# A change to a kernel

A Trainium2 kernel in Tile. Each change is traced through the code before it is run; then its result is given, and at the end why.

## The inputs

From the reference program:

~~~python
D_MODEL = 2048
BATCH = 1
SEQ = 256
DEPTH = 1
HEAD_DIM = 128
ATTN_WIDTH = D_MODEL // 2
ATTN_HEADS = ATTN_WIDTH // HEAD_DIM
CONV_WIDTH = D_MODEL - ATTN_WIDTH
CONV_GROUPS = CONV_WIDTH // HEAD_DIM
MIX_WIDTH = ATTN_WIDTH + CONV_WIDTH
IN_WIDTH = 3 * ATTN_WIDTH + 2 * CONV_WIDTH
DILATED_PATTERNS = ((128, 1), (512, 4), (2048, 16))
CONV_KERNEL = 31
D_FF = 5632
ROPE_THETA = 10000.0
NORM_EPS = 1e-6
N_MOD = 9
MASK_VALUE = -1e30
kernel_name = "hybrid_dilated_attn_conformer_conv_macaron"
_first_inputs = setup_inputs
_narrow_inputs = setup_inputs
~~~

The reference program's inputs, by name, type and shape:

~~~text
x: float32 [1, 256, 2048]
c: float32 [1, 2048]
w_ada: float32 [1, 2048, 18432]
b_ada: float32 [1, 18432]
ffn1_pre_g: float32 [1, 2048]
ffn1_w_gate: float32 [1, 2048, 5632]
ffn1_w_up: float32 [1, 2048, 5632]
ffn1_w_down: float32 [1, 5632, 2048]
ffn1_post_g: float32 [1, 2048]
mix_pre_g: float32 [1, 2048]
w_in: float32 [1, 2048, 5120]
conv_w: float32 [1, 31, 1024]
conv_b: float32 [1, 1024]
conv_ln_g: float32 [1, 1024]
conv_ln_b: float32 [1, 1024]
attn_out_g: float32 [1, 1024]
conv_out_g: float32 [1, 1024]
w_out: float32 [1, 2048, 2048]
mix_post_g: float32 [1, 2048]
ffn2_pre_g: float32 [1, 2048]
ffn2_w_gate: float32 [1, 2048, 5632]
ffn2_w_up: float32 [1, 2048, 5632]
ffn2_w_down: float32 [1, 5632, 2048]
ffn2_post_g: float32 [1, 2048]
~~~

## The kernel

This version passes the check below.

~~~python
from contextlib import ExitStack
import numpy as np
import concourse.bass as bass
import concourse.tile as tile
from concourse import mybir
from concourse._compat import with_exitstack
F32 = mybir.dt.float32
F32R = mybir.dt.float32r
AF = mybir.ActivationFunctionType
ALU = mybir.AluOpType
AX = mybir.AxisListType
PSUM = bass.MemoryType.PSUM
P = 128
D = 2048
S = 256
NT = S // P
F = 5632
NK = D // P
BLK = 512
HD = 128
HEADS = 8
HB = 4
AW = 1024
CW = 1024
NCT = CW // P
TAPS = 31
PAD = TAPS // 2
EPS = 1e-6
CH = 2
MW = 1024
JF = 4
TAIL1 = 7
TAIL_AT1 = (("hh2", "hl2"), ("hh3", "hl3"), ("gs", "ac"))
HEAD1 = 8
HEAD_AT1 = (("ah0", "al0"), ("ah1", "al1"), ("ah2", "al2"), ("ah3", "al3"))
HEAD_AT2 = TAIL_AT2 = (("ah0", "ah1"), ("ah2", "ah3"), ("al2", "al3"), ("ah5", "al5"))
CRATE = 1.8
LRATE = 0.72
MRATE = 0.8
RD = 2
AD = 2
UD = 1
RAW = 7
HILO = 4
SLOT = -(-4 * (S + 2 * PAD) // 64) * 64
STAGES1 = ((0, 4), (4, 8), (8, 12), (12, 16))
STAGES2 = ((0, 4), (4, 10), (10, 16))
@with_exitstack
def encoder_layer(ctx, tc, a, consts, out):
    nc = tc.nc
    keep = ctx.enter_context(tc.tile_pool(name="keep", bufs=1))
    wpool = ctx.enter_context(tc.tile_pool(name="wpool", bufs=HILO))
    mpool = ctx.enter_context(tc.tile_pool(name="mpool", bufs=2))
    work = ctx.enter_context(tc.tile_pool(name="work", bufs=1))
    psum = ctx.enter_context(tc.tile_pool(name="psum", bufs=3 * NT, space=PSUM))
    tpsum = ctx.enter_context(tc.tile_pool(name="tpsum", bufs=2, space=PSUM))
    dram = ctx.enter_context(tc.tile_pool(name="dram", bufs=1, space=bass.MemoryType.DRAM))
    def f32(t):
        return t.bitcast(F32)
    def tr_ps(name):
        return tpsum.tile([P, 512], F32, tag="tr", name=name)
    def mm_ps(name):
        return [psum.tile([P, BLK], F32, tag="mm", name=f"{name}_t{t}") for t in range(NT)]
    def small(name, n, dt=F32):
        return work.tile([P, n], dt, tag="small", bufs=12, name=name)
    def junk(name):
        return work.tile([P, BLK], F32, tag="junk", name=name)
    lanes = []
    def lane(gen, rate):
        entry = [gen, rate, 0.0]
        lanes.append(entry)
        return entry
    def step(entry):
        try:
            next(entry[0])
        except StopIteration:
            lanes.remove(entry)
    later = []
    def defer(chunks, fn):
        later.append([chunks, fn])
    def tick():
        for entry in list(later):
            entry[0] -= 1
            if entry[0] <= 0:
                later.remove(entry)
                entry[1]()
        for entry in list(lanes):
            entry[2] += entry[1]
            while entry[2] >= 1.0 and entry in lanes:
                entry[2] -= 1.0
                step(entry)
    def drain(entry):
        while entry in lanes:
            step(entry)
    def drain_all():
        for entry in list(lanes):
            drain(entry)
    ident = keep.tile([P, P], F32, name="ident")
    crow = work.tile([NK, P], F32, tag="rows", name="crow")
    nc.scalar.dma_start(crow, a["c"].rearrange("o (j p) -> (o j) p", p=P))
    nc.scalar.dma_start(ident, consts["ident"])
    ones = keep.tile([P, P], F32, name="ones")
    nc.vector.memset(ones, 1.0)
    mhalf = keep.tile([P, 1], F32, name="mhalf")
    nc.vector.memset(mhalf, -0.5)
    cact = keep.tile([P, NK], F32, name="cact")
    ps = tr_ps("ps_c")
    nc.tensor.transpose(ps[:, :NK], crow, ident[:NK, :NK])
    nc.scalar.activation(cact, ps[:, :NK], AF.Silu)
    pcols = {}
    def load_cols(names, i):
        rows = work.tile([P, P], F32, tag="rows", name=f"rows{i}")
        at = 0
        for name in names:
            n = a[name].shape[1] // P
            nc.gpsimd.dma_start(rows[at:at + n, :], a[name].rearrange("o (j p) -> (o j) p", p=P))
            pcols[name] = (at, n, i)
            at += n
        prm = keep.tile([P, sum(a[n].shape[1] for n in names) // P], F32, name=f"prm{i}")
        ps = tr_ps(f"ps_prm{i}")
        nc.tensor.transpose(ps[:, :at], rows[:at, :], ident[:at, :at])
        nc.scalar.copy(prm[:, :at], ps[:, :at])
        pcols[i] = prm
    def pcol(name, j=None):
        o, n, i = pcols[name]
        prm = pcols[i]
        return prm[:, o:o + n] if j is None else prm[:, o + j:o + j + 1]
    x = keep.tile([P, NT, D], F32, name="x")
    w_ada = a["w_ada"]
    b_ada = a["b_ada"]
    def mod_sum(vs, c0, n):
        both = mpool.tile([P, MW], F32, tag="acc", name=f"acc{vs[0]}_{c0}")
        nc.gpsimd.memset(both, 0.0)
        accs = []
        for m, v in enumerate(vs):
            n0 = v * D + c0
            acc = both[:, m * n:(m + 1) * n]
            nc.gpsimd.dma_start(acc[0:1, :], b_ada[0:1, n0:n0 + n])
            accs.append(acc)
        kt = CH * BLK // n
        for j0 in range(0, NK, kt):
            ws = []
            for v in vs:
                n0 = v * D + c0
                raw = wpool.tile([P, CH, BLK], F32, tag="raw", bufs=RAW, name=f"ada{v}_{c0}_{j0}")
                w = raw.rearrange("p a b -> p (a b)").rearrange("p (j n) -> p j n", n=n)
                nc.sync.dma_start(w, w_ada[j0 * P:(j0 + kt) * P, n0:n0 + n].rearrange(
                    "(j p) n -> p j n", p=P))
                ws.append(w)
            for j in range(kt):
                for w, acc in zip(ws, accs):
                    tc.keep_in_program_order(nc.vector.scalar_tensor_tensor(
                        acc, w[:, j, :], cact[:, j0 + j:j0 + j + 1], acc,
                        op0=ALU.mult, op1=ALU.add))
            for v in vs:
                yield
        return accs
    def mod_cols(vs, dsts, c0, n):
        accs = yield from mod_sum(vs, c0, n)
        for v, dst, acc in zip(vs, dsts, accs):
            for m in range(0, n, BLK):
                nj = min(BLK, n - m) // P
                ps = tr_ps(f"psc{v}_{c0 + m}")
                for j in range(nj):
                    nc.tensor.transpose(ps[:, j * P:(j + 1) * P], acc[:, m + j * P:m + (j + 1) * P],
                                        ident)
                jk = junk(f"jc{v}_{c0 + m}")
                for j in range(nj):
                    d = (c0 + m) // P + j
                    nc.scalar.activation(jk[:, :P], ps[:, j * P:(j + 1) * P], AF.Copy,
                                         accum_out=dst[:, d:d + 1])
    def affine_tiles(i):
        return (keep.tile([P, NK], F32, name=f"A{i}"), keep.tile([P, NK], F32, name=f"B{i}"))
    def mod_affine(vsh, vsc, gname, A, B, c0, n):
        if 2 * n <= MW:
            yield from mod_cols((vsc, vsh), (A, B), c0, n)
        else:
            yield from mod_cols((vsc,), (A,), c0, n)
            yield from mod_cols((vsh,), (B,), c0, n)
        j0, j1 = c0 // P, (c0 + n) // P
        nc.vector.scalar_tensor_tensor(A[:, j0:j1], A[:, j0:j1], 1.0, pcol(gname)[:, j0:j1],
                                       op0=ALU.add, op1=ALU.mult)
    def mod_gate(v, gname, factor, gc):
        for c0 in range(0, D, MW):
            yield from mod_cols((v,), (gc,), c0, MW)
        nc.vector.scalar_tensor_tensor(gc, gc, factor, pcol(gname), op0=ALU.mult, op1=ALU.mult)
    def gate_tile(gc, i):
        G = [slot(f"a{p}4", [P, NT, BLK], f"G{i}{p}") for p in "hl"]
        ps = tr_ps(f"psg{i}")
        nc.tensor.transpose(ps[:NK, :P], gc, ident)
        rows = work.tile([P, P], F32, tag="rows", name=f"grow{i}")
        nc.scalar.copy(rows[:NK, :], ps[:NK, :P])
        line = dram.tile([1, D], F32, name=f"gline{i}")
        nc.gpsimd.dma_start(line.rearrange("o (j p) -> (o j) p", p=P), rows[:NK, :])
        for m, g in enumerate(G):
            nc.gpsimd.dma_start(g.rearrange("p a b -> p (a b)"),
                                line[0:1, m * MW:(m + 1) * MW].to_broadcast([P, MW]))
        return G
    def slot(tag, shape, name, dt=F32):
        n = int(np.prod(shape[1:]))
        t = work.tile([P, SLOT if tag in ("ah5", "al5") else 4 * S], dt, tag=tag, name=name)[:, :n]
        if len(shape) == 3:
            t = t.rearrange("p (a b) -> p a b", b=shape[2])
        elif len(shape) == 4:
            t = t.rearrange("p (a b c) -> p a b c", b=shape[2], c=shape[3])
        return t
    class Parts:
        def __init__(self, base, tag, slots):
            self.base, self.tag, self.hi, self.lo = base, tag, [], []
            for i in slots:
                self.add(i)
        def add(self, i):
            self.put(len(self.hi), f"{self.tag}h{i}", f"{self.tag}l{i}")
        def put(self, n, hi, lo):
            for parts, tag, p in ((self.hi, hi, "h"), (self.lo, lo, "l")):
                parts.extend([None] * (n + 1 - len(parts)))
                parts[n] = slot(tag, [P, 4, S], f"{self.base}{p}{n}", F32R)
        def h(self, k, n=1):
            return self.hi[k // 4][:, k % 4:k % 4 + n, :]
        def l(self, k, n=1):
            return self.lo[k // 4][:, k % 4:k % 4 + n, :]
    def wchunk(w, r0, kt, cols, name, at=None):
        raw = wpool.tile([P, CH, BLK], F32, tag="raw", bufs=RAW, name=f"raw_{name}")
        if at is None:
            hi = wpool.tile([P, CH, BLK], F32R, tag="hi", name=f"hi_{name}")
            lo = wpool.tile([P, CH, BLK], F32R, tag="lo", name=f"lo_{name}")
        else:
            hi = slot(at[0], [P, CH, BLK], f"hi_{name}", F32R)
            lo = slot(at[1], [P, CH, BLK], f"lo_{name}", F32R)
        r, h, l = raw[:, :kt, :], hi[:, :kt, :], lo[:, :kt, :]
        n = BLK // len(cols)
        for m, n0 in enumerate(cols):
            nc.sync.dma_start(r[:, :, m * n:(m + 1) * n],
                              w[r0:r0 + kt * P, n0:n0 + n].rearrange("(j p) n -> p j n", p=P))
        nc.scalar.copy(h, r)
        nc.vector.tensor_tensor(l, r, f32(h), op=ALU.subtract)
        return h, l
    class Group:
        def __init__(self, ps, xT, w, k0, nk, n0, name, first=True, last=True, kx=0):
            self.ps, self.xT, self.w, self.k0, self.nk, self.name = ps, xT, w, k0, nk, name
            self.cols = n0 if isinstance(n0, tuple) else (n0,)
            self.first, self.last, self.kx = first, last, kx
            self.chunks = -(-nk // CH)
        def load(self, c, at=None):
            kt = min(CH, self.nk - c * CH)
            return wchunk(self.w, (self.k0 + c * CH) * P, kt, self.cols, f"{self.name}_{c}", at)
        def products(self, c, t, hl):
            ts = slice(t * P, (t + 1) * P)
            o = self.ps[t]
            for j in range(min(CH, self.nk - c * CH)):
                k = c * CH + j
                xh = self.xT.h(self.kx + k)[:, 0, ts]
                xl = self.xT.l(self.kx + k)[:, 0, ts]
                h, l = hl[0][:, j, :], hl[1][:, j, :]
                nc.tensor.matmul(o, xh, h, start=self.first and k == 0, stop=False)
                nc.tensor.matmul(o, xh, l, start=False, stop=False)
                nc.tensor.matmul(o, xl, h, start=False, stop=self.last and k == self.nk - 1)
    def load_all(work, places=()):
        return [g.load(c, places[n] if n < len(places) else None) for n, (g, c) in enumerate(work)]
    def in_step(work, places=(), hls=None):
        if hls is None:
            hls = load_all(work, places)
        for t in range(NT):
            for (g, c), hl in zip(work, hls):
                g.products(c, t, hl)
        for _ in work:
            tick()
    def group(*args, tail=0, places=(), **kw):
        g = Group(*args, **kw)
        for c in range(g.chunks - tail):
            in_step([(g, c)])
        if tail:
            in_step([(g, c) for c in range(g.chunks - tail, g.chunks)], places)
    def square_sum(src, dst, name):
        nc.scalar.activation(junk(name)[:, :src.shape[-1]], src, AF.Square, accum_out=dst)
    def rstd_parts(ssp, n, name, act=False, keep_in=None):
        k = ssp.shape[-1]
        ms = small(f"s_{name}", 1)
        r = work.tile([P, 1], F32, tag=keep_in, bufs=NT, name=name) if keep_in else small(name, 1)
        if act:
            nc.scalar.activation(junk(f"j_{name}")[:, :k], ssp, AF.Copy, scale=1.0 / n, bias=EPS / k,
                                 accum_out=ms)
        else:
            nc.vector.tensor_reduce(ms, ssp, axis=AX.X, op=ALU.add)
            nc.vector.tensor_scalar(ms, ms, 1.0 / n, EPS, op0=ALU.mult, op1=ALU.add)
        nc.gpsimd.tensor_tensor(r, ms, mhalf, op=ALU.pow)
        return r
    def split_to(dst, k, n, src, ts=slice(0, S)):
        hi, lo = dst.h(k, n)[:, :, ts], dst.l(k, n)[:, :, ts]
        nc.scalar.copy(hi, src)
        nc.vector.tensor_tensor(lo, src, f32(hi), op=ALU.subtract)
    def pre_norm(hT, rs, A, B, j0, j1, i, t0=0, t1=NT):
        n = (t1 - t0) * P
        for j in range(j0, j1, 2):
            ps = tr_ps(f"pst{i}_{j}_{t0}")
            for t in range(t0, t1):
                xn = work.tile([P, 2 * P], F32, tag="xn", bufs=3, name=f"xn{i}_{j}_{t}")
                nc.vector.tensor_scalar(xn, x[:, t, j * P:(j + 2) * P], rs[t], None, op0=ALU.mult)
                for jj in range(2):
                    o = jj * S + (t - t0) * P
                    nc.tensor.transpose(ps[:, o:o + P], xn[:, jj * P:(jj + 1) * P], ident)
            hf = work.tile([P, 2, S], F32, tag="hf", bufs=2, name=f"hf{i}_{j}_{t0}")
            h = hf[:, :, :n]
            for jj in range(2):
                o = ps[:, jj * S:jj * S + n]
                nc.scalar.activation(h[:, jj, :], o, AF.Identity,
                                     bias=B[:, j + jj:j + jj + 1], scale=A[:, j + jj:j + jj + 1])
            split_to(hT, j, 2, h, slice(t0 * P, t1 * P))
    def transposed(src, ps, n=2):
        for jj in range(n):
            for t in range(NT):
                nc.tensor.transpose(ps[:, jj * S + t * P:jj * S + (t + 1) * P],
                                    src[:, t, jj * P:(jj + 1) * P], ident)
        return ps.rearrange("p (j s) -> p j s", s=S)
    def post_block(f, ssp, G, t, db):
        square_sum(f[db][:, t, :], ssp[:, t * 4 + db:t * 4 + db + 1], "jp")
        nc.vector.tensor_tensor(f[db][:, t, :], f[db][:, t, :], G[db // 2][:, db % 2, :],
                                op=ALU.mult)
    def f_tiles(i, tags=("fs0", "fs1", "fs2", "fs3")):
        return [slot(tag, [P, NT, BLK], f"f{i}_{db}") for db, tag in enumerate(tags)]
    def post_rstd(ssp, i, t):
        return rstd_parts(ssp[:, t * 4:(t + 1) * 4], D, f"pr{i}_{t}")
    def post_add(f, r, i, t):
        sx = small(f"sx{i}_{t}", 4)
        for db in range(4):
            xs = x[:, t, db * BLK:(db + 1) * BLK]
            nc.vector.scalar_tensor_tensor(xs, f[db][:, t, :], r, xs, op0=ALU.mult, op1=ALU.add)
            square_sum(xs, sx[:, db:db + 1], "jx")
        return rstd_parts(sx, D, f"r{i}_{t}", keep_in="rx")
    def next_norm(hT, f, ssp, A, B, j1, i, evict):
        evict(0)
        rs = [post_add(f, post_rstd(ssp, i, 0), i, 0)]
        pre_norm(hT, rs, A, B, 0, JF, i, 0, 1)
        evict(1)
        rs.append(post_add(f, post_rstd(ssp, i, 1), i, 1))
        pre_norm(hT, rs, A, B, JF, j1, i, 0, 1)
        pre_norm(hT, rs, A, B, 0, j1, i, 1, 2)
        return rs
    def act_out(aT, i, gs, pu, name):
        k0 = 4 * len(aT.hi)
        ac = work.tile([P, NT, BLK], F32, tag="ac", name=f"ac{name}")
        for t in range(NT):
            nc.vector.tensor_tensor(ac[:, t, :], pu[t], gs[:, t, :], op=ALU.mult)
        def turn(q):
            src = transposed(ac[:, :, q * 256:(q + 1) * 256], tr_ps(f"pa{name}_{q}"))
            split_to(aT, k0 + 2 * q, 2, src)
        aT.add(i)
        defer(AD, lambda: turn(0))
        defer(AD + 1, lambda: turn(1))
    def gs_tile(name):
        return work.tile([P, NT, BLK], F32, tag="gs", name=f"gs{name}")
    def ffn_up(aT, slot_i, hT, wg, wu, b, i):
        pg = mm_ps(f"pg{i}_{b}")
        group(pg, hT, wg, 0, NK, b * BLK, f"g{i}_{b}")
        gs = gs_tile(f"{i}_{b}")
        for t in range(NT):
            nc.scalar.activation(gs[:, t, :], pg[t], AF.Silu)
        pu = mm_ps(f"pu{i}_{b}")
        group(pu, hT, wu, 0, NK, b * BLK, f"u{i}_{b}")
        act_out(aT, slot_i, gs, pu, f"{i}_{b}")
    def ffn_down(f, aT, wd, ba, bb, th, G, ssp, i):
        for db in range(4):
            pd = mm_ps(f"pd{i}_{th}_{db}")
            group(pd, aT, wd, ba * 4, (bb - ba) * 4, db * BLK, f"d{i}_{th}_{db}",
                  tail=TAIL1 if th == 1 and db == 3 else 0, places=TAIL_AT1)
            def evict(t, db=db, pd=pd):
                if th == 0:
                    nc.scalar.copy(f[db][:, t, :], pd[t])
                else:
                    nc.vector.tensor_tensor(f[db][:, t, :], pd[t], f[db][:, t, :], op=ALU.add)
                    post_block(f, ssp, G, t, db)
            if th == 1 and db == 3:
                return evict
            for t in range(NT):
                evict(t)
    ROUNDS = ((0, 6, (0, 1, 2, 3, 4, 5)), (6, 11, (0, 1, 2, 3, 5)))
    def ffn_start(hT, wg, wu, i, stages, mods_of, norm_of, last_lane, begin=None):
        nb = ROUNDS[0][1]
        aT = Parts(f"a{i}_0", "a", ())
        sums = {}
        for b in range(nb):
            for n, w in enumerate("gu"):
                sums[w, b] = slot(f"a{'hl'[n]}{b}" if b < 4 else f"fs{2 * (b - 4) + n}",
                                  [P, NT, BLK], f"sum{w}{i}_{b}")
        def open_group(w, b, s, ka, kb, ps, first=True, last=True):
            wt = wg if w == "g" else wu
            return Group(ps, hT, wt, ka, kb - ka, b * BLK, f"{w}{i}_{b}_{s}_{ka}", kx=ka,
                         first=first, last=last)
        def run(g):
            for c in range(g.chunks):
                in_step([(g, c)])
        order = [(w, b) for b in range(nb) for w in "gu"]
        for s, (k0, k1) in enumerate(stages):
            begun, ahead = {}, 0
            if s == 0 and begin:
                begun, ahead = begin(open_group, run, order)
            nxt = None
            if s + 1 < len(stages):
                nxt = lane(mods_of(s + 1), 4 * (stages[s + 1][1] - k1) / (nb * (k1 - k0) - 2 - ahead))
            else:
                lane(*last_lane)
            for w, b in order:
                if nxt is not None and (w, b) == order[-1]:
                    drain(nxt)
                    norm_of(s + 1)
                ps, ka = begun.get((w, b), (None, k0))
                if ps is None:
                    ps = mm_ps(f"p{w}{i}_{b}_{s}")
                if ka < k1:
                    run(open_group(w, b, s, ka, k1, ps, first=ka == k0))
                dst = sums[w, b]
                for t in range(NT):
                    if s == 0:
                        nc.scalar.copy(dst[:, t, :], ps[t])
                    else:
                        nc.vector.tensor_tensor(dst[:, t, :], ps[t], dst[:, t, :], op=ALU.add)
                if s + 1 == len(stages):
                    if w == "g":
                        gs = gs_tile(f"{i}_{b}")
                        for t in range(NT):
                            nc.scalar.activation(gs[:, t, :], dst[:, t, :], AF.Silu)
                    else:
                        act_out(aT, ROUNDS[0][2][b], gs, [dst[:, t, :] for t in range(NT)], f"{i}_{b}")
        return aT
    def ffn_rest(hT, aT, wg, wu, wd, gate, i):
        for th, (ba, bb, slots) in enumerate(ROUNDS):
            if th > 0:
                aT = Parts(f"a{i}_{th}", "a", ())
                for b in range(ba, bb):
                    ffn_up(aT, slots[b - ba], hT, wg, wu, b, i)
            else:
                f = f_tiles(i)
                ssp = small(f"ssp{i}", 8)
            G = gate() if th == 1 else None
            evict = ffn_down(f, aT, wd, ba, bb, th, G, ssp, i)
        return f, ssp, evict
    A1, B1 = affine_tiles(1)
    A2, B2 = affine_tiles(2)
    A3, B3 = affine_tiles(3)
    def stage_mods(vsh, vsc, gname, A, B, k0, k1):
        while k0 < k1:
            n = min(BLK // P, k1 - k0)
            yield from mod_affine(vsh, vsc, gname, A, B, k0 * P, n * P)
            k0 += n
    def ffn1_mods(s):
        return stage_mods(0, 1, "ffn1_pre_g", A1, B1, *STAGES1[s])
    def ffn2_mods(s):
        return stage_mods(6, 7, "ffn2_pre_g", A3, B3, *STAGES2[s])
    sx = [small(f"sx0_{t}", 4) for t in range(NT)]
    first = ffn1_mods(0)
    for n in range(4 * STAGES1[0][1]):
        next(first)
        if n % 2 == 1 and n < 8:
            db = n // 2
            for t in range(NT):
                xs = x[:, t, db * BLK:(db + 1) * BLK]
                nc.sync.dma_start(xs, a["x"][t * P:(t + 1) * P, db * BLK:(db + 1) * BLK])
                square_sum(xs, sx[t][:, db:db + 1], "jx")
        if n == 0:
            load_cols(("ffn1_pre_g", "mix_pre_g", "ffn2_pre_g", "ffn1_post_g", "mix_post_g",
                       "ffn2_post_g"), 0)
    rs = [rstd_parts(sx[t], D, f"r0_{t}", act=True, keep_in="rx") for t in range(NT)]
    for _ in first:
        pass
    nc.vector.memset(work.tile([P, 16], F32, name="gap"), 0.0)
    hT = Parts("h1", "h", range(4))
    pre_norm(hT, rs, A1, B1, *STAGES1[0], "1_0")
    def begin2(open_group, run, order):
        in_step(ahead2, hls=hls2 + load_all(ahead2[4:]))
        return {k: (g.ps, STAGES2[0][1]) for k, g in heads2.items()}, len(ahead2)
    load_cols(("conv_b", "conv_ln_g", "conv_ln_b", "attn_out_g", "conv_out_g"), 1)
    g1, g2, g3 = [keep.tile([P, NK], F32, name=f"gc{i}") for i in (1, 2, 3)]
    def later_mods():
        yield from mod_gate(2, "ffn1_post_g", 0.5, g1)
        for c0 in range(0, D, MW):
            yield from mod_affine(3, 4, "mix_pre_g", A2, B2, c0, MW)
        yield from mod_gate(5, "mix_post_g", 1.0, g2)
    aT = ffn_start(hT, a["ffn1_w_gate"], a["ffn1_w_up"], 1, STAGES1, ffn1_mods,
                   lambda s: pre_norm(hT, rs, A1, B1, *STAGES1[s], f"1_{s}"),
                   (later_mods(), LRATE))
    f, ssp, evict = ffn_rest(hT, aT, a["ffn1_w_gate"], a["ffn1_w_up"], a["ffn1_w_down"],
                             lambda: gate_tile(g1, 1), 1)
    drain_all()
    QC = BLK // 2
    hT = Parts("h2", "h", range(4))
    ps_c0 = mm_ps("pc0")
    c0 = Group(ps_c0, hT, a["w_in"], 0, NK, (3 * AW, 3 * AW + CW), "c0")
    ahead = [(c0, c) for c in range(HEAD1)]
    hls = load_all(ahead[:4], HEAD_AT1)
    rs = next_norm(hT, f, ssp, A2, B2, NK, 2, evict)
    in_step(ahead, hls=hls + load_all(ahead[4:]))
    w_in = a["w_in"]
    cos = work.tile([P, NT, HD // 2], F32, name="cos")
    sin = work.tile([P, NT, 2, HD // 2], F32, name="sin")
    lnc = work.tile([P, NT, S], F32, name="lnc")
    nc.sync.dma_start(cos, consts["cos"].rearrange("(t p) h -> p t h", p=P))
    nc.sync.dma_start(sin, consts["sin"].rearrange("(t p) (r h) -> p t r h", p=P, r=2))
    nc.sync.dma_start(lnc, consts["lnc"].rearrange("(t p) k -> p t k", p=P))
    cw = work.tile([P, NCT, TAPS], F32, name="cw")
    cwr = work.tile([TAPS, CW], F32, tag="gs", name="cwr")
    nc.sync.dma_start(cwr, a["conv_w"])
    for ct in range(NCT):
        ps = tr_ps(f"pcw{ct}")
        nc.tensor.transpose(ps[:, :TAPS], cwr[:, ct * P:(ct + 1) * P], ident[:TAPS, :TAPS])
        nc.scalar.copy(cw[:, ct, :], ps[:, :TAPS])
    UW = S + 2 * PAD
    uT = [slot(f"a{p}5", [P, 4, UW], f"uT{p}") for p in "hl"]
    co = [slot(f"ah{i}", [P, 4, S], f"co{i}") for i in range(2)]
    attn = [slot(f"ah{2 + i}", [P, NT, BLK], f"attn{i}") for i in range(2)]
    for u in uT:
        nc.gpsimd.memset(u[:, :, :PAD], 0.0)
        nc.gpsimd.memset(u[:, :, PAD + S:], 0.0)
    def in_group(o, name):
        ps = mm_ps(f"p{name}")
        group(ps, hT, w_in, 0, NK, o, name)
        return ps
    def conv():
        for ct in range(0, NCT, 2):
            for k in range(TAPS):
                for c in (ct, ct + 1):
                    d = co[c // 4][:, c % 4, :]
                    src = uT[c // 4][:, c % 4, k:k + S]
                    w = cw[:, c, k:k + 1]
                    if k == 0:
                        nc.vector.tensor_scalar(d, src, w, pcol("conv_b", c), op0=ALU.mult,
                                                op1=ALU.add)
                    else:
                        nc.vector.scalar_tensor_tensor(d, src, w, d, op0=ALU.mult, op1=ALU.add)
                yield
    def rope_T(pt, name, tag):
        src = [p.rearrange("p (h r e) -> p h r e", h=HB, r=2) for p in pt]
        ra = gs_tile(f"ra_{name}")
        rb = work.tile([P, NT, BLK], F32, tag="ac", name=f"rb_{name}")
        rav = ra.rearrange("p t (h r e) -> p t h r e", h=HB, r=2)
        rbv = rb.rearrange("p t (h r e) -> p t h r e", h=HB, r=2)
        c = [cos[:, t, None, None, :].to_broadcast([P, HB, 2, HD // 2]) for t in range(NT)]
        for t in range(NT):
            nc.vector.tensor_tensor(rav[:, t], src[t], c[t], op=ALU.mult)
            for r in range(2):
                sg = sin[:, t, r, None, :].to_broadcast([P, HB, HD // 2])
                nc.vector.tensor_tensor(rbv[:, t, :, r, :], src[t][:, :, 1 - r, :], sg, op=ALU.mult)
            nc.gpsimd.tensor_tensor(ra[:, t, :], ra[:, t, :], rb[:, t, :], op=ALU.add)
        T = slot(tag, [P, HB, S], f"T{name}")
        def turn(q):
            pst = transposed(ra[:, :, q * 256:(q + 1) * 256], tr_ps(f"prt_{name}_{q}"))
            nc.scalar.copy(T[:, 2 * q:2 * q + 2, :], pst)
        defer(RD, lambda: turn(0))
        defer(RD + 1, lambda: turn(1))
        return T
    scale = HD ** -0.5
    v_of = {}
    sa = small("sa", 4)
    def attention(hb, qT, kT):
        eTs = [slot(f"al{2 + i}", [P, 2, NT, S], f"eT{hb}_{i}") for i in range(2)]
        sms, zs = {}, {}
        def scores(h):
            pss = tr_ps(f"pss{hb}_{h}")
            for t in range(NT):
                nc.tensor.matmul(pss[:, t * S:(t + 1) * S], qT[:, h, t * P:(t + 1) * P], kT[:, h, :],
                                 start=True, stop=True)
            sm = work.tile([P, NT, S], F32, tag="hf", bufs=2, name=f"sm{hb}_{h}")
            nc.vector.scalar_tensor_tensor(sm, pss.rearrange("p (t k) -> p t k", k=S), scale, lnc,
                                           op0=ALU.mult, op1=ALU.add)
            nmx = small(f"nmx{hb}_{h}", NT)
            nc.vector.tensor_reduce(nmx, sm, axis=AX.X, op=ALU.max, negate=True)
            z = work.tile([P, NT], F32, tag="z", bufs=5, name=f"z{hb}_{h}")
            for t in range(NT):
                nc.scalar.activation(sm[:, t, :], sm[:, t, :], AF.Exp, bias=nmx[:, t:t + 1], scale=1.0,
                                     accum_out=z[:, t:t + 1])
            nc.vector.reciprocal(z, z)
            sms[h], zs[h] = sm, z
        def turn(h):
            pse = tr_ps(f"pse{hb}_{h}")
            for kt in range(NT):
                for t in range(NT):
                    nc.tensor.transpose(pse[:, kt * S + t * P:kt * S + (t + 1) * P],
                                        sms[h][:, t, kt * P:(kt + 1) * P], ident)
            nc.scalar.copy(eTs[h // 2][:, h % 2], pse.rearrange("p (k s) -> p k s", s=S))
        def output(h):
            eT, v = eTs[h // 2][:, h % 2], v_of[hb]
            pso = tr_ps(f"pso{hb}_{h}")
            for t in range(NT):
                for kt in range(NT):
                    nc.tensor.matmul(pso[:, t * HD:(t + 1) * HD], eT[:, kt, t * P:(t + 1) * P],
                                     v[:, kt, h * HD:(h + 1) * HD], start=(kt == 0), stop=(kt == NT - 1))
            for t in range(NT):
                nc.scalar.activation(attn[hb][:, t, h * HD:(h + 1) * HD], pso[:, t * HD:(t + 1) * HD],
                                     AF.Copy, scale=zs[h][:, t:t + 1])
        for _ in range(RD + 1):
            yield
        for n in range(HB + 1):
            if n < HB:
                scores(n)
                yield
            if n > 0:
                turn(n - 1)
                yield
        while hb not in v_of:
            yield
        for h in range(HB):
            output(h)
            yield
        for t in range(NT):
            square_sum(attn[hb][:, t, :], sa[:, t * 2 + hb:t * 2 + hb + 1], "ja")
    mT = Parts("m", "h", ())
    def attn_parts(hb, hi, lo):
        mT.put(hb, hi, lo)
        for q in range(2):
            k = hb * 4 + 2 * q
            src = transposed(attn[hb][:, :, q * 256:(q + 1) * 256], tr_ps(f"pma{k}"))
            h = work.tile([P, 2, S], F32, tag="hf", bufs=2, name=f"hfm_{k}")
            for jj in range(2):
                nc.scalar.activation(h[:, jj, :], src[:, jj, :], AF.Copy,
                                     scale=pcol("attn_out_g", k + jj))
            split_to(mT, k, 2, h)
            yield
    def heads(hb):
        qT = rope_T(in_group(hb * BLK, f"q{hb}"), f"q{hb}", f"fs{2 * hb}")
        kT = rope_T(in_group(AW + hb * BLK, f"k{hb}"), f"k{hb}", f"fs{2 * hb + 1}")
        def chain():
            yield from attention(hb, qT, kT)
            yield
            yield from attn_parts(hb, *(("fs0", "fs1") if hb == 0 else ("hh1", "hl1")))
        att = chain()
        if hb == 1:
            att = lane(att, 1.0)
        pv = in_group(2 * AW + hb * BLK, f"v{hb}")
        v = slot(f"al{hb}", [P, NT, BLK], f"v{hb}")
        for t in range(NT):
            nc.scalar.copy(v[:, t, :], pv[t])
        v_of[hb] = v
        return att
    def chan_sum(src, name):
        ps = tr_ps(name)
        for ct in range(NCT):
            nc.tensor.matmul(ps[:, :S], ones, src(ct), start=(ct == 0), stop=(ct == NCT - 1))
        return ps[:, :S]
    def co_at(ct):
        return co[ct // 4][:, ct % 4, :]
    def rstd_cols(ps, n, name):
        rep = work.tile([P, S], F32, tag="ln", name=f"rep{name}")
        nc.scalar.activation(rep, ps, AF.Copy, scale=1.0 / n, bias=EPS)
        yield
        pt = tr_ps(f"pt{name}")
        for t in range(NT):
            nc.tensor.transpose(pt[:, t * P:(t + 1) * P], rep[:, t * P:(t + 1) * P], ident)
        r = small(f"rc{name}", NT)
        nc.vector.tensor_copy(r, pt.rearrange("p (t s) -> p t s", s=P)[:, :NT, 0])
        nc.gpsimd.tensor_tensor(r, r, mhalf.to_broadcast([P, NT]), op=ALU.pow)
        return r
    def layer_norm():
        sqt = [slot(f"a{p}5", [P, 4, S], f"sq{p}") for p in "hl"]
        def sq(ct):
            return sqt[ct // 4][:, ct % 4, :]
        mu = work.tile([P, S], F32, tag="ln", name="mu")
        nc.scalar.activation(mu, chan_sum(co_at, "psmu"), AF.Copy, scale=1.0 / CW)
        yield
        for ct in range(NCT):
            nc.vector.tensor_tensor(co_at(ct), co_at(ct), mu, op=ALU.subtract)
            nc.scalar.activation(sq(ct), co_at(ct), AF.Square)
            if ct % 4 == 3:
                yield
        yield
        rl = yield from rstd_cols(chan_sum(sq, "psvar"), CW, "l")
        yield
        ps = tr_ps("psrl")
        for t in range(NT):
            nc.tensor.matmul(ps[:, t * P:(t + 1) * P], rl[:, t:t + 1].to_broadcast([P, P]), ident,
                             start=True, stop=True)
        rlr = work.tile([P, S], F32, tag="ln", name="rlr")
        nc.scalar.copy(rlr, ps[:, :S])
        yield
        for ct in range(NCT):
            c = co_at(ct)
            nc.vector.tensor_tensor(c, c, rlr, op=ALU.mult)
            nc.scalar.activation(c, c, AF.Silu, bias=pcol("conv_ln_b", ct),
                                 scale=pcol("conv_ln_g", ct))
            if ct % 2 == 1:
                yield
        for ct in range(0, NCT, 2):
            if ct % 4 == 0:
                mT.put(2 + ct // 4, f"hh{2 + ct // 4}", f"hl{2 + ct // 4}")
            h = work.tile([P, 2, S], F32, tag="hf", bufs=2, name=f"hfc_{ct}")
            for jj in range(2):
                nc.scalar.activation(sq(ct + jj), co_at(ct + jj), AF.Square)
                nc.vector.tensor_scalar(h[:, jj, :], co_at(ct + jj), pcol("conv_out_g", ct + jj), None,
                                        op0=ALU.mult)
            split_to(mT, 8 + ct, 2, h)
            yield
        rc["conv"] = yield from rstd_cols(chan_sum(sq, "pscr"), CW, "c")
    def conv_chain():
        yield from conv()
        conv_entry[1] = 1.0
        while 1 not in v_of:
            yield
        yield from layer_norm()
    rc = {}
    conv_entry = None
    for g in range(CW // QC):
        ps = in_group((3 * AW + g * QC, 3 * AW + CW + g * QC), f"c{g}") if g else ps_c0
        gs = gs_tile(f"c{g}")
        ac = work.tile([P, NT, BLK], F32, tag="ac", name=f"cac{g}")
        for t in range(NT):
            nc.scalar.activation(gs[:, t, :QC], ps[t][:, QC:], AF.Sigmoid)
            nc.vector.tensor_tensor(ac[:, t, :QC], ps[t][:, :QC], gs[:, t, :QC], op=ALU.mult)
        def turn(g=g, ac=ac):
            nonlocal conv_entry
            src = transposed(ac[:, :, :QC], tr_ps(f"pcu{g}"))
            c = 2 * (g % 2)
            nc.scalar.copy(uT[g // 2][:, c:c + 2, PAD:PAD + S], src)
            if g == 0:
                conv_entry = lane(conv_chain(), CRATE)
        defer(UD, turn)
    G2 = gate_tile(g2, 2)
    att0 = lane(heads(0), 1.0)
    att1 = heads(1)
    drain(att0)
    att1[1] = 1.4
    mods = lane(ffn2_mods(0), MRATE)
    f = f_tiles("m", ("fs2", "fs3", "al0", "al1"))
    ssp = small("sspm", 8)
    w_out = a["w_out"]
    pos = [mm_ps(f"po{db}") for db in range(3)]
    for db in range(3):
        group(pos[db], mT, w_out, 0, 4, db * BLK, f"oa{db}", last=False)
    drain(att1)
    ra = [rstd_parts(sa[:, t * 2:t * 2 + 2], AW, f"ra{t}") for t in range(NT)]
    for db in range(4):
        if db < 3:
            po = pos[db]
            group(po, mT, w_out, 4, 4, db * BLK, f"ob{db}", first=False, kx=4)
        else:
            po = mm_ps("po3")
            group(po, mT, w_out, 0, 8, db * BLK, "oa3")
        for t in range(NT):
            nc.scalar.activation(f[db][:, t, :], po[t], AF.Copy, scale=ra[t])
    drain(conv_entry)
    drain(mods)
    r2 = rc["conv"]
    pcs = [None] * 4
    def conv_group(db):
        pcs[db] = mm_ps(f"pc{db}")
        return Group(pcs[db], mT, w_out, 8, 8, db * BLK, f"oc{db}", kx=8)
    def evict_c(db, t):
        nc.vector.scalar_tensor_tensor(f[db][:, t, :], pcs[db][t], r2[:, t:t + 1],
                                       f[db][:, t, :], op0=ALU.mult, op1=ALU.add)
        post_block(f, ssp, G2, t, db)
    for db in range(2):
        g = conv_group(db)
        for c in range(g.chunks):
            in_step([(g, c)])
        for t in range(NT):
            evict_c(db, t)
    both = [conv_group(db) for db in (2, 3)]
    in_step([(g, c) for g in both for c in range(g.chunks)], TAIL_AT2)
    def evict(t):
        for db in (2, 3):
            evict_c(db, t)
    hT = Parts("h3", "h", range(4))
    heads2 = {}
    for w, b in (("g", 0), ("u", 0), ("g", 1)):
        heads2[w, b] = Group(mm_ps(f"p{w}2_{b}_0"), hT, a["ffn2_w_gate" if w == "g" else "ffn2_w_up"], 0,
                             STAGES2[0][1], b * BLK, f"{w}2_{b}_0_0")
    ahead2 = [(g, c) for g in heads2.values() for c in range(g.chunks)]
    hls2 = load_all(ahead2[:4], HEAD_AT2)
    rs = next_norm(hT, f, ssp, A3, B3, STAGES2[0][1], 3, evict)
    aT = ffn_start(hT, a["ffn2_w_gate"], a["ffn2_w_up"], 2, STAGES2, ffn2_mods,
                   lambda s: pre_norm(hT, rs, A3, B3, *STAGES2[s], f"3_{s}"),
                   (mod_gate(8, "ffn2_post_g", 0.5, g3), 0.3), begin2)
    f, ssp, evict = ffn_rest(hT, aT, a["ffn2_w_gate"], a["ffn2_w_up"], a["ffn2_w_down"],
                             lambda: gate_tile(g3, 3), 2)
    for t in range(NT):
        evict(t)
        r = post_rstd(ssp, 4, t)
        for db in range(4):
            s = slice(db * BLK, (db + 1) * BLK)
            o = f[db][:, t, :]
            nc.vector.scalar_tensor_tensor(o, o, r, x[:, t, s], op0=ALU.mult, op1=ALU.add)
            nc.sync.dma_start(out[t * P:(t + 1) * P, s], o)
def _constants():
    half = HD // 2
    inv = np.float32(10000.0) ** (-np.arange(half, dtype=np.float32) / np.float32(half))
    ang = np.arange(S, dtype=np.float32)[:, None] * inv.astype(np.float32)[None, :]
    ang = ang.astype(np.float64)
    i = np.arange(S)[:, None]
    j = np.arange(S)[None, :]
    count = np.zeros((S, S), np.int64)
    for window, dilation in ((128, 1), (512, 4), (2048, 16)):
        n = window // (2 * dilation)
        count += ((i - j) % dilation == 0) & (np.abs(i - j) // dilation <= n)
    lnc = np.where(count > 0, np.log(np.maximum(count, 1)), -1e30)
    return {
        "ident": np.eye(P, dtype=np.float32),
        "cos": np.cos(ang).astype(np.float32),
        "sin": np.concatenate([-np.sin(ang), np.sin(ang)], axis=1).astype(np.float32),
        "lnc": lnc.astype(np.float32),
    }
_LAYERED = ("w_ada", "ffn1_w_gate", "ffn1_w_up", "ffn1_w_down", "w_in", "conv_w", "w_out",
            "ffn2_w_gate", "ffn2_w_up", "ffn2_w_down", "x")
_INS = ("x", "c", "w_ada", "b_ada", "ffn1_pre_g", "ffn1_w_gate", "ffn1_w_up", "ffn1_w_down",
        "ffn1_post_g", "mix_pre_g", "w_in", "conv_w", "conv_b", "conv_ln_g", "conv_ln_b",
        "attn_out_g", "conv_out_g", "w_out", "mix_post_g", "ffn2_pre_g", "ffn2_w_gate",
        "ffn2_w_up", "ffn2_w_down", "ffn2_post_g")
def kernel(**inputs):
    import concourse.bacc as _bacc
    from concourse.bass_utils import run_bass_kernel_spmd as _run
    nc = _bacc.Bacc("TRN2", target_bir_lowering=False, num_devices=1)
    arrays, a, consts = {}, {}, {}
    for name in _INS:
        v = np.ascontiguousarray(inputs[name])
        if name in _LAYERED:
            v = v.reshape(v.shape[1:])
        arrays[f"in_{name}"] = v
        a[name] = nc.dram_tensor(f"in_{name}", v.shape, mybir.dt.from_np(v.dtype),
                                 kind="ExternalInput").ap()
    for name, v in _constants().items():
        arrays[f"const_{name}"] = v
        consts[name] = nc.dram_tensor(f"const_{name}", v.shape, mybir.dt.from_np(v.dtype),
                                      kind="ExternalInput").ap()
    out = nc.dram_tensor("out", (S, D), F32, kind="ExternalOutput").ap()
    with tile.TileContext(nc) as tc:
        encoder_layer(tc, a, consts, out)
    r = _run(nc, [arrays], core_ids=[0])
    return r.results[0]["out"].reshape(1, S, D)
~~~

## The check

Each version is built for the chip and then run in the instruction-level simulator with its race detector on. The run must end, and the outputs must be finite and agree with the reference within bounds. A version can fail by a data race, a semaphore race, a deadlock, NaN or inf, wrong values, a read of memory that it has not written, or a refusal by the build. The simulator fills memory that was never written with NaN and refuses most reads of bytes that still belong to an earlier tile. Tile gives a tile its slot at its first write; tiles of one tag take their slots in the order in which the code first writes them, while other ready work may be reordered; a deadlock over slots is found when the kernel is built.

## Change 1, to the kernel above

~~~diff
--- before.py
+++ after.py
@@ -44,6 +44,7 @@
 HILO = 4
 SLOT = -(-4 * (S + 2 * PAD) // 64) * 64
 STAGES1 = ((0, 4), (4, 8), (8, 12), (12, 16))
+EARLY = 2
 STAGES2 = ((0, 4), (4, 10), (10, 16))
 @with_exitstack
 def encoder_layer(ctx, tc, a, consts, out):
@@ -447,8 +448,8 @@
     def ffn2_mods(s):
         return stage_mods(6, 7, "ffn2_pre_g", A3, B3, *STAGES2[s])
     sx = [small(f"sx0_{t}", 4) for t in range(NT)]
-    first = ffn1_mods(0)
-    for n in range(4 * STAGES1[0][1]):
+    first = stage_mods(0, 1, "ffn1_pre_g", A1, B1, 0, EARLY)
+    for n in range(4 * EARLY):
         next(first)
         if n % 2 == 1 and n < 8:
             db = n // 2
@@ -464,7 +465,21 @@
         pass
     nc.vector.memset(work.tile([P, 16], F32, name="gap"), 0.0)
     hT = Parts("h1", "h", range(4))
-    pre_norm(hT, rs, A1, B1, *STAGES1[0], "1_0")
+    pre_norm(hT, rs, A1, B1, 0, EARLY, "1_0")
+    def begin1(open_group, run, order):
+        k1 = STAGES1[0][1]
+        gs = {}
+        rest = stage_mods(0, 1, "ffn1_pre_g", A1, B1, EARLY, k1)
+        for w, b in order[:3]:
+            gs[w, b] = open_group(w, b, 0, 0, k1, mm_ps(f"p{w}1_{b}_0"))
+        for g in gs.values():
+            in_step([(g, 0)])
+        for _ in rest:
+            pass
+        pre_norm(hT, rs, A1, B1, EARLY, k1, "1_0b")
+        for g in gs.values():
+            in_step([(g, 1)])
+        return {k: (g.ps, k1) for k, g in gs.items()}, 2 * len(gs)
     def begin2(open_group, run, order):
         in_step(ahead2, hls=hls2 + load_all(ahead2[4:]))
         return {k: (g.ps, STAGES2[0][1]) for k, g in heads2.items()}, len(ahead2)
@@ -477,7 +492,7 @@
         yield from mod_gate(5, "mix_post_g", 1.0, g2)
     aT = ffn_start(hT, a["ffn1_w_gate"], a["ffn1_w_up"], 1, STAGES1, ffn1_mods,
                    lambda s: pre_norm(hT, rs, A1, B1, *STAGES1[s], f"1_{s}"),
-                   (later_mods(), LRATE))
+                   (later_mods(), LRATE), begin1)
     f, ssp, evict = ffn_rest(hT, aT, a["ffn1_w_gate"], a["ffn1_w_up"], a["ffn1_w_down"],
                              lambda: gate_tile(g1, 1), 1)
     drain_all()
~~~

### Trace

1. Hunks in order.
 - Hunk 1 adds the constant `EARLY = 2`.
 - Hunk 2 replaces `ffn1_mods(0)` by `stage_mods(0, 1, "ffn1_pre_g", A1, B1, 0, EARLY)` and shortens the loop to `4 * EARLY` trips. It touches tags raw, acc, tr, junk and columns of `A1`, `B1`.
 - Hunk 3 narrows the first `pre_norm` to blocks 0..1 and defines `begin1`. That touches six "mm" PSUM tiles, tags raw, hi, lo, acc, junk, xn, hf, tr, columns of `A1`, `B1` and `hT` blocks 2..3.
 - Hunk 4 passes `begin1` as the last positional argument of `ffn_start`.

2. Hunk 2, trip count. In `stage_mods`, `n = min(BLK // P, k1 - k0)` = min(4, 2) = 2, so `mod_affine` runs with c0=0, n=256. `2 * n <= MW` holds (512 ≤ 1024), so `mod_cols((1, 0), (A1, B1), 0, 256)` runs. In `mod_sum`, `kt = CH * BLK // n` = 1024/256 = 4, giving j0 = 0, 4, 8, 12. Each has two yields, so there are 8 in all. The loop calls `next(first)` for n = 0..7: eight yields, no StopIteration. The old count was kt=2, eight j0 values, 16 yields, against 16 trips, so the formula carries over.

3. Does the shorter loop still load all of x? The guard is `n % 2 == 1 and n < 8`, which fires at n = 1, 3, 5, 7, giving db = 0, 1, 2, 3. The last trip, n=7, is inside range(8). All four column blocks of both row tiles are loaded, and all of `sx[t][:, 0:4]` is written. `load_cols` fires at n=0, before the `pcol(gname)` read that comes after the eighth yield.

4. Shapes with n=256. `raw` is [P, 2, 512], flattened to 1024 and viewed as (4, 256); the DMA source is 4·128 rows by 256 columns. Trip j0=0 covers w_ada rows 0..511, j0=4 rows 512..1023, and the last, j0=12, rows 1536..2047. The multiplier column `cact[:, j0 + j:...]` reaches 15 of 16. The accumulators are `both[:, 0:256]` and `both[:, 256:512]`, inside the 1024-wide tile that `memset(both, 0.0)` fills, so the transposes read no unwritten bytes. In `mod_cols`, m takes only 0, nj = min(512, 256)//128 = 2, and d = 0, 1. The closing instruction updates `A[:, 0:2]`.

5. First `pre_norm`: `range(0, 2, 2)` gives j=0 only. It reads A1 and B1 columns 0, 1, just written, and writes `dst.h(0, 2)`, which is `hi[0][:, 0:2, :]`, and the same part of lo. Blocks 2 and 3 of that tile stay unwritten here. Who writes them before a matmul reads them? That goes to step 8.

6. Calling `begin1`. The signature ends `stages, mods_of, norm_of, last_lane, begin=None`, and the new call passes `(later_mods(), LRATE), begin1`; positions match. Inside, `begin(open_group, run, order)` runs only at s == 0. `order[:3]` is (g,0), (u,0), (g,1). `open_group(w, b, 0, 0, k1, mm_ps(...))` binds ka=0, kb=4, ps: nk=4, kx=0, chunks=2, first and last both True. The closure reads `hT` and `rs` during `ffn_start`, before `hT = Parts("h2", ...)` or `next_norm` rebinds either, so both are the round-one values.

7. PSUM. Three groups of NT=2 tiles make 6 "mm" tiles; the pool has `bufs=3 * NT` = 6. The tr pool takes the remaining 2 of 8 banks. So six accumulations stay open together, each in its own bank. The Trainium skill's PSUM page says `first_mm` clears bits over the 2 KiB bank containing the output, and only that bank. Transposes made in between go to the tr banks. Thus no open sum loses its bits.

8. The three first steps: `in_step([(g, 0)])` takes k = 0, 1: it reads `hT.h(0)` and `hT.h(1)`, written in step 5, with `start` at k == 0. `stop` needs k == 3, so the sum stays open. The tick finds `lanes` and `later` both empty, since `nxt = lane(...)` comes after `begin`. Then `rest` runs with k0=2, c0=256, n=256: d = (256 + 0)//128 + j = 2, 3, and `A[:, 2:4]` is finished. The loop `for _ in rest: pass` drains it completely. `pre_norm(..., 2, 4, "1_0b")` takes j=2 and writes `hi[0][:, 2:4, :]`. Last, `in_step([(g, 1)])` takes k = 2, 3: weight rows `(0 + 2) * P` = 256..511, hT blocks 2, 3, `stop` at k=3. This settles the question of step 5: the writer precedes the reader in the trace, and Tile turns that into a wait.

9. Could the write of blocks 2..3 race the matmuls still reading blocks 0..1 of the same tile? The bytes are disjoint, and Tile tracks the accesses to the tile; a coarser tracker would only delay the write. The same holds for columns 2, 3 of A1 and B1 against activations reading columns 0, 1.

10. Slot deadlock. Tag raw has 7 slots. The first writes are 3 weight chunks, then 8 ada chunks, then 3 weight chunks. The first three need hi and lo slots (4 each) and free PSUM, and depend only on blocks 0..1. None waits for a later ada tile. Their raw slots free after the copy and the subtract. The ada chunks free after `scalar_tensor_tensor`, whose inputs are cact and acc; acc is a second tile in a bufs=2 pool. The last three weight chunks need hi and lo from matmuls of chunk 0, which are ready to finish; the fourth slot and then released ones serve them. The VectorE subtract of chunk 1 does not block the norm that its matmuls need, since the norm comes first. `keep_in_program_order` only keeps an order that the trace already has. No cycle appears. The tr, junk, xn and hf rings are used in sequence, each tr, xn and hf tile read before the next turn; the junk tiles are only written.

11. After the return. The dictionary gives (ps, 4), so `if ka < k1` is 4 < 4, false, and the three sums are copied to `dst`. With `start` once and `stop` at k=3, they hold the complete k = 0..3 products. The fourth order entry calls `mm_ps` after the copies of (g,0), which release its two banks. `ahead` = 6; the rate is 4·4/(6·4 − 2 − 6) = 16/16 = 1.0. The denominator is positive, and `drain(nxt)` covers any remainder. Stage 1 starts at `STAGES1[1]` = (4, 8), so blocks 2..3 are neither skipped nor summed twice.

12. Names and space. The names `pg1_0_0`, `pu1_0_0`, `pg1_1_0` would otherwise come from the skipped branch, so they occur once. The suffix "1_0b" differs from the stage suffixes. No new tag or larger shape appears, so SBUF does not grow. Each operand has the kind its engine already takes: 256-wide DMA runs, SBUF sums, fp32r products.

13. Weighing. No fault was found. The riskiest new access is the chunk-1 matmul's read of `hT` blocks 2..3; `pre_norm(hT, rs, A1, B1, EARLY, k1, "1_0b")`, after the drained `rest`, closes it. Next is the six open banks, closed by `bufs=3 * NT`. The values keep the same sums in the same k order. The forecast is that the version passes.

Verdict before the run: it passes the check (chance of passing: 94 in 100).

### Result

The version passed the check. It also gave the right result on a Trainium2 chip.

## Why change 1 passed

A near version read memory that it had not written, or went out of bounds:

~~~text
RuntimeError: Attempt to read data for sbuf tensor sx0_0_94 (id: 18) accessed memory that's partially uninitialized
~~~

From that version to this one:

~~~diff
--- before.py
+++ after.py
@@ -450,5 +450,5 @@
     sx = [small(f"sx0_{t}", 4) for t in range(NT)]
     first = stage_mods(0, 1, "ffn1_pre_g", A1, B1, 0, EARLY)
-    for n in range(2 * EARLY):
+    for n in range(4 * EARLY):
         next(first)
         if n % 2 == 1 and n < 8:
~~~

The near version broke in the loop that loads `x`. That loop rides on the trips of the modulation generator, and halving the blocks to `EARLY` = 2 also changes the generator's yields. With 256 columns, `kt = CH * BLK // n` is 4, so j0 takes four values with two yields each: eight yields. `for n in range(4 * EARLY):` makes eight trips. The guard `n % 2 == 1 and n < 8` fires at n = 1, 3, 5, 7, so db = 0 to 3 and all four columns of each `sx[t]` are written before `rstd_parts(sx[t], ...)` reads them.

The near version ran `range(2 * EARLY)`, four trips, so db was only 0 and 1. The generator was still finished by `for _ in first:`, but columns 2 and 3 of `sx` and half of `x` were never written. The four-column read in `rstd_parts` is the only read of that tile in the code, and the message names `sx0_0_94` as partly uninitialized. The rule is in the check's text and the message: a version can fail by a read of memory that it has not written, as this one did.

The later split is safe by code order: `begin1` multiplies blocks 0 and 1, drains `rest`, and normalizes blocks 2 and 3 before chunk 1 reads them. Its six open sums fit `bufs=3 * NT`.

The trace in hindsight. The forecast was right. Step 3 decided it: it listed n = 1, 3, 5, 7 and found every column of `sx` written, which is exactly what the near version lacked. The recounts agree: eight yields in step 2, six PSUM tiles in step 7, weight rows 256 to 511 in step 8, rate 16/16 = 1.0 in step 11.



The pass settles for the build the slot question of step 10, and for the simulator's race detector the partial write of `hT` in step 9. The chip's right result comes from its own run. Step 9 rested partly on how Tile tracks disjoint bytes, though it covered the coarser case too. The step 13 ranking put the `hT` read first, while the near version broke at the load loop.

To carry over. When a loop that carries other loads is shortened along with a generator, recount its trips against the guard inside it, and check that every column the next reduction reads is written.
